# A change to a kernel

A Trainium2 kernel in raw Bass. Each change is traced through the code before it is run; then its result is given, and at the end why.

## The inputs

From the reference program:

~~~python
D_MODEL = 1024
BATCH = 1
SEQ = 256
DEPTH = 2
N_META = 16
D_CONV = 512
CONV_A_WIDTH = 3
DN_HEADS = 4
DN_HEAD_DIM = 128
DN_DIM = DN_HEADS * DN_HEAD_DIM
DN_CONV_WIDTH = 4
DN_CHUNK = 64
D_MIX = D_CONV + DN_DIM
IN_DIM = 3 * D_CONV + 4 * DN_DIM + 2 * DN_HEADS
SWA_HEADS = 16
SWA_KV_HEADS = 4
SWA_HEAD_DIM = 64
SWA_WINDOW = 128
SWA_BLOCK = 128
D_FF = 2816
FFN_CONV_WIDTH = 3
EPS = 1e-6
N_EVEN = (DEPTH + 1) // 2
N_ODD = DEPTH // 2
N_HEADS = 16
HEAD_DIM = D_MODEL // N_HEADS
D_FF_2 = 4 * D_MODEL
N_MIXERS = 2
N_A_LAYERS = (DEPTH + 1) // 2
N_B_LAYERS = DEPTH // 2
NUM_BUCKETS = 32
MAX_DISTANCE = 128
MOBA_BLOCK = 256
MOBA_TOPK = 3
MOBA_Q_CHUNK = 64
DSA_Q_LORA = 256
DSA_KV_LORA = 256
IDX_HEADS = 8
IDX_DIM = 64
DSA_TOPK_MAX = 256
DSA_Q_CHUNK = 128
DSA_IN_DIM = DSA_Q_LORA + DSA_KV_LORA + IDX_DIM + IDX_HEADS
NEG = -1e30
_drawn_inputs = setup_inputs
def setup_inputs(seed=0):
    out = dict(first_inputs(seed))
    for name, value in second_inputs(seed + 1).items():
        if name != "x":
            out[name + "_2"] = value
    return out
def setup_inputs(seed=0):
    import zlib
    import numpy as np
    out = dict(_drawn_inputs(seed))
    spreads = {}
    factors = {'swa_q_norm_w': 5.555,
     'swa_k_norm_w': 5.458,
     'swa_sinks': 8.0,
     'dsa_g_q_2': 3.002,
     'dsa_g_kv_2': 4.969}
    for name, (base, spread) in spreads.items():
        noise = np.random.default_rng([zlib.crc32(name.encode()), seed]).standard_normal(out[name].shape)
        drawn = base * np.exp(spread * noise) if base else spread * noise
        out[name] = __import__('jax').numpy.asarray(drawn.astype(out[name].dtype))
    for name, factor in factors.items():
        out[name] = (out[name] * factor).astype(out[name].dtype)
    return out
~~~

## The kernel

This version passes the check below. Parts that the changes do not touch are left out, as marked.

~~~python
from contextlib import ExitStack
import numpy as np
import concourse.bass as bass
from concourse import mybir
F32 = mybir.dt.float32
F32R = mybir.dt.float32r
ALU = mybir.AluOpType
ACT = mybir.ActivationFunctionType
AX_X = mybir.AxisListType.X
P = 128
D = 1024
KD = D // P
META = 16
SEQ = 256
T = META + SEQ
DFF = 2816
DFF2 = 4096
GATES = DFF // P
# ... lines 19 to 27 left out
LINEARS = (
    ("mix_in", 29, KD, 1, 1), ("mix_out", 8, KD, 1, 1),
    ("up0", 2 * GATES, KD, 1, 1), ("down0", 8, GATES, 2, 1),
    ("swa_in", 12, KD, 1, 1), ("swa_out", 8, KD, 1, 1),
    ("up1", 2 * GATES, KD, 1, 1), ("down1", 8, GATES, 2, 1),
    ("moba_in", 24, KD, 1, 1), ("moba_out", 8, KD, 1, 1),
    ("mlp_up0", DFF2 // P, KD, 1, 1), ("mlp_down0", 8, DFF2 // P, 4, 1),
    ("dsa_in", 6, KD, 1, 1), ("dsa_q", 12, 2, 1, 4), ("dsa_k", 8, 2, 1, 4), ("dsa_v", 2, KD, 1, 1),
    ("dsa_out", 8, KD, 1, 1),
    ("mlp_up1", DFF2 // P, KD, 1, 1), ("mlp_down1", 8, DFF2 // P, 4, 1),
# ... lines 38 to 59 left out
class Linear:
    def __init__(self, name, tiles, chunks, per_tile, per_piece, piece0, tile0):
        self.name, self.tiles, self.chunks = name, tiles, chunks
        self.per_tile, self.per_piece = per_tile, per_piece
        self.piece0, self.tile0 = piece0, tile0
        self.pieces = tiles * per_tile // per_piece
        self.width = chunks * per_piece // per_tile * P
def plan():
    out, piece, tile = {}, 0, 0
    for name, tiles, chunks, per_tile, per_piece in LINEARS:
        out[name] = Linear(name, tiles, chunks, per_tile, per_piece, piece, tile)
        piece += out[name].pieces
        tile += tiles
    return out, piece
LIN, NPIECES = plan()
WIDTHS = [lin.width for lin in LIN.values() for _ in range(lin.pieces)]
IN_UP = 3
def build(nc, x_t, weights, params_d, consts_d, rel_scratch, out_t):
    ctx = ExitStack()
    with ctx:
        sems = {}
        def S(name):
            if name not in sems:
                sems[name] = ctx.enter_context(nc.semaphore(name))
            return sems[name]
        base = (nc.sbuf_base + 31) // 32 * 32
        words = (nc.sbuf_usable_end - base) // 4 // 8 * 8
        ctx.enter_context(nc.sbuf_tensor("slab", [P, words], F32))
        top, where = [0], {}
        def place(at, name, shape, dt=F32):
            n = 1
            for s in shape[1:]:
                n *= s
            assert at + n <= words, (name, at + n, words)
            return nc.alloc_sbuf_tensor_at(name, shape, dt, offset=base + 4 * at), at + (n + 7) // 8 * 8
        def sb(name, shape, dt=F32):
            at = top[0]
            t, top[0] = place(at, name, shape, dt)
            where[t.name] = at
            return t
        raw = sb("raw", [P, RING, SLOT])
# ... lines 101 to 108 stand in the diff
        cst = sb("cst", [P, NCONST])
        rstd = sb("rstd", [P, T])
        std = sb("std", [P, T])
        sq = sb("sq", [P, T])
        acc = sb("acc", [P, T])
        eps = sb("eps", [P, 2])
        gb = sb("gb", [P, 2, IN_UP + T])
        cb = sb("cb", [P, 2, T])
        sg = sb("sg", [P, 2, T])
        vr = sb("vr", [P, 2, T])
        av = sb("av", [P, 2, T])
        small = sb("small", [P, 64])
        relv = sb("relv", [HEADS, VLEN])
        u_at = top[0]
# ... lines 123 to 129 stand in the diff
                t, at = place(at, name, shape)
                out.append(t)
            assert at <= u_end, (specs[-1][0], at, u_end)
            return out
        def sb_alias(name, shape, over):
            return place(where[over.name], name, shape)[0]
        def C(name, n=P):
            a, w = CONST_AT[name]
            return cst[0:n, a:a + w]
        def prm_col(name, j=0, n=P):
            a = PARAM_AT[name][0] + j
            return prm[0:n, a:a + 1] if isinstance(a, int) else prm[0:n, bass.ds(a, 1)]
        bank = [ctx.enter_context(nc.psum_tensor(f"bank{i}", [P, 512], F32)) for i in range(8)]
        ident = C("ident")
        block = ctx.enter_context(nc.Block())
        landed = [S(f"landed{i}") for i in range(RING)]
        hi_ready = S("hi_ready")
        lo_ready = S("lo_ready")
        piece_used = S("piece_used")
        evac_done = S("evac_done")
        x_hi_ready, x_lo_ready = S("x_hi_ready"), S("x_lo_ready")
        y_hi_ready, y_lo_ready = S("y_hi_ready"), S("y_lo_ready")
        a_ready, a_hi_ready, a_lo_ready = S("a_ready"), S("a_hi_ready"), S("a_lo_ready")
        acc_done, ms_done, std_done, rstd_done = (S("acc_done"), S("ms_done"), S("std_done"),
                                                  S("rstd_done"))
        loaded = S("loaded")
        part_loaded = [S(f"part_loaded{i}") for i in range(KD // 2)]
        eps_set = S("eps_set")
        dve_own, act_own, pool_own = S("dve_own"), S("act_own"), S("pool_own")
        out_done = S("out_done")
        NORMS = {"mix_in": 0, "up0": 1, "swa_in": 2, "up1": 3, "moba_in": 4, "mlp_up0": 5,
                 "dsa_in": 6, "mlp_up1": 7, "final": 8}
        Y0 = {"mix_out": 0, "swa_out": 8, "moba_out": 16, "dsa_q": 24, "dsa_out": 28}
        A0 = {"down0": 0, "down1": GATES, "mlp_down0": 2 * GATES,
              "mlp_down1": 2 * GATES + DFF2 // P}
        PAIR0 = {"up0": 0, "up1": GATES}
        PART0 = {"dsa_q": 0, "dsa_k": 9}
        ACT0 = {"up0": 0, "up1": GATES, "mlp_up0": 2 * GATES, "mlp_up1": 2 * GATES + DFF2 // P}
        NORM_W = {"mix_in": ("attn_w", 0), "up0": ("ffn_w", 0), "swa_in": ("attn_w", 8),
                  "up1": ("ffn_w", 8), "moba_in": ("ln_attn", 0), "mlp_up0": ("ln_mlp", 0),
                  "dsa_in": ("ln_attn", 8), "mlp_up1": ("ln_mlp", 8)}
        RESID = {"mix_out": "up0", "down0": "swa_in", "swa_out": "up1", "down1": "moba_in",
                 "moba_out": "mlp_up0", "mlp_down0": "dsa_in", "dsa_out": "mlp_up1",
                 "mlp_down1": "final"}
        ORDER = [name for name, *_ in LINEARS]
# ... lines 175 to 181 stand in the diff
            if name == "swa_out" or (name == "up1" and t % 2 == 0):
                return META - LAG, SEQ + LAG
            return (META, SEQ) if name in SECOND or name in ("up1", "down1") else (0, T)
# ... lines 185 to 191 stand in the diff
                return m2[:, c, 0, :], m2[:, c, 1, :]
            if name == "dsa_k":
                c += 2
# ... lines 195 to 201 stand in the diff
            return g % RING, g // RING + 1 + i * (step // RING)
        fin = sb_alias("fin", [P, KD, SEQ], y_hi)
        last_sq = sb_alias("last_sq", [P, SEQ], cb)
        f_std, f_rec = small[:, 0:2], small[:, 2:4]
        F_GROUPS = ((0, 3), (3, 3), (6, 1), (7, 1))
        def act_round(act, g, i=0, step=RING):
            if g >= END_PIECE:
                return
            slot, turn = at_piece(g, i, step)
            act.wait_ge(landed[slot], 16 * (g // RING + 1) + i * (16 * step // RING))
            if g >= RING:
                act.wait_ge(piece_used, g - RING + 1 + i * step)
            nc.scalar.activation(w_hi[:, slot, 0:WIDTHS[g]], raw[:, slot, 0:WIDTHS[g]],
                                 ACT.Copy).then_inc(hi_ready, 1)
        def dve_rest(dve, g, i=0, step=RING):
            if g >= END_PIECE:
                return
            slot, _ = at_piece(g, i, step)
            dve.wait_ge(hi_ready, g + 1 + i * step)
            nc.vector.tensor_tensor(w_lo[:, slot, 0:WIDTHS[g]], raw[:, slot, 0:WIDTHS[g]],
                                    w_hi[:, slot, 0:WIDTHS[g]].bitcast(F32),
                                    ALU.subtract).then_inc(lo_ready, 1)
        def wait_tile(eng, lin, t, i=0, step=0):
            if lin.per_piece > 1 and t % lin.per_piece < lin.per_piece - 1:
                inner = PART0[lin.name] + t // lin.per_piece * (lin.per_piece - 1) + t % lin.per_piece + 1
                eng.wait_ge(S("part_done"), inner)
                return
            pieces = (t // lin.per_piece + 1) * lin.per_tile
            eng.wait_ge(piece_used, lin.piece0 + pieces + i * (step * lin.per_tile // lin.per_piece))
        def tile_bank(lin, t):
            if lin is LIN["mix_in"] and t >= Q0:
                return bank[t % 2]
            if lin in (LIN["swa_in"], LIN["moba_in"]):
                return bank[(lin.tile0 + t) % 2]
            return bank[(lin.tile0 + t) % BANKS]
        def pe_tile(pe, lin, t, i=0, step=0, ready=None, part=None):
            a, n = cols(lin.name, t)
            out = tile_bank(lin, t)[:, 0:n]
            pair = tile_bank(lin, t)[:, 0:2 * n] if merged(lin, t) else None
            part = part or (0, lin.chunks)
            if part[0] == 0 and lin.tile0 + t >= BANKS:
                two = lin in (LIN["swa_in"], LIN["moba_in"]) or (lin is LIN["mix_in"] and t >= Q0)
                behind = 2 if two else BANKS
                pe.wait_ge(evac_done, lin.tile0 + t - behind + 1 + i * step)
# ... lines 246 to 268 left out
        def norm_sum(pe, name):
            k = NORMS[name]
            a, n = (META, SEQ) if name in SECOND or name == "final" else (0, T)
# ... lines 272 to 274 left out
        def pe_linear(pe, name, tiles=None):
# ... lines 276 to 278 left out
                if name in NORMS:
                    pe.wait_ge(x_lo_ready, 8 * NORMS[name] + c + 1)
                elif name in A0:
                    pe.wait_ge(a_lo_ready, A0[name] + c + 1)
                elif name == "dsa_k":
                    pe.wait_ge(y_lo_ready, Y0["dsa_q"] + 2 + c + 1)
                else:
                    pe.wait_ge(y_lo_ready, Y0[name] + c + 1)
            begun, chunk = {"mix_out": (3, MIX_EARLY), "swa_out": (2, SWA_EARLY), "moba_out": (3, MOBA_EARLY),
                            "dsa_out": (3, DSA_EARLY)}.get(name, (0, 0))
            for t in range(begun):
                pe_tile(pe, lin, t, ready=ready if t == 0 else None, part=(chunk, KD))
            for t in range(begun, min(4, tiles)):
                pe_tile(pe, lin, t, ready=ready if t == 0 else None)
                if t == 0 and name in NORMS:
                    norm_sum(pe, name)
            rounds = tiles // 4 - 1
            if lin.per_piece == 1 and rounds > 0:
                with pe.Fori(0, rounds) as i:
                    for t in range(4):
                        pe_tile(pe, lin, 4 + t, i, 4)
                rest = range(4 * (rounds + 1), tiles)
            else:
                rest = range(4, tiles)
            for t in rest:
                pe_tile(pe, lin, t)
        def act_std(act, name):
            k = NORMS[name]
            n = SEQ if name in SECOND or name == "final" else T
            act.wait_ge(ms_done, k + 1)
            nc.scalar.activation(std[:, 0:n], bank[4][:, 0:n], ACT.Sqrt, bias=eps[:, 0:1],
                                 scale=1.0 / D).then_inc(std_done, 1)
        def dve_rstd(dve, name):
            k = NORMS[name]
            n = SEQ if name in SECOND or name == "final" else T
            dve.wait_ge(std_done, k + 1)
            nc.vector.reciprocal(rstd[:, 0:n], std[:, 0:n]).then_inc(rstd_done, 1)
            dve.wait_ge(rstd_done, k + 1)
        def norm_w(name, c):
# ... lines 318 to 329 stand in the diff
            pool_count[0] += 1
            ins.then_inc(pool_own, 1)
            pool.wait_ge(pool_own, pool_count[0])
        def pool_squares(pool, c, last):
            if c == 0:
                ins = nc.gpsimd.tensor_tensor(acc[:], h[:, c, :], h[:, c, :], ALU.mult)
            else:
                pool_link(pool, nc.gpsimd.tensor_tensor(sq[:], h[:, c, :], h[:, c, :], ALU.mult))
                ins = nc.gpsimd.tensor_tensor(acc[:], acc[:], sq[:], ALU.add)
            if c == last:
                ins.then_inc(acc_done, 1)
            else:
                pool_link(pool, ins)
        dve_count, act_count = [0], [0]
        def dve_link(dve, ins):
            dve_count[0] += 1
            ins.then_inc(dve_own, 1)
            dve.wait_ge(dve_own, dve_count[0])
        def act_link(act, ins):
            act_count[0] += 1
            ins.then_inc(act_own, 1)
            act.wait_ge(act_own, act_count[0])
        def dve_resid(dve, name):
            lin = LIN[name]
            nxt = RESID[name]
            a, n = cols(name)
            for t in range(lin.tiles):
                short = lin.per_tile == 1
                if not short:
                    for q in range(lin.per_tile):
                        dve_rest(dve, lin.piece0 + t * lin.per_tile + q + AHEAD)
                wait_tile(dve, lin, t)
                if merged(lin, t):
                    dve_link(dve, nc.vector.tensor_tensor(h[:, t, a:a + n], tile_bank(lin, t)[:, n:2 * n],
                                                          h[:, t, a:a + n], ALU.add))
                nc.vector.tensor_tensor(h[:, t, a:a + n], tile_bank(lin, t)[:, 0:n], h[:, t, a:a + n],
                                        ALU.add).then_inc(evac_done, 1)
                if short and t < lin.tiles - 1:
                    dve_rest(dve, lin.piece0 + t + AHEAD)
# ... lines 369 to 374 left out
        def act_resid(act, name):
            lin = LIN[name]
            for t in range(lin.tiles):
# ... lines 378 to 380 left out
                act.wait_ge(evac_done, lin.tile0 + t + 1)
                if RESID[name] != "final":
                    act_x_hi(act, RESID[name], t)
                else:
                    if t == KD - 1:
                        nc.scalar.activation(last_sq[:], h[:, t, META:T], ACT.Square).then_inc(S("last_squared"), 1)
                    nc.scalar.activation(fin[:, t, :], h[:, t, META:T], ACT.Copy,
# ... lines 388 to 390 left out
        def pool_resid(pool, name):
            lin = LIN[name]
            for t in range(lin.tiles - (RESID[name] == "final")):
                pool.wait_ge(evac_done, lin.tile0 + t + 1)
# ... lines 395 to 408 left out
        def dve_gated(dve, name):
            lin = LIN[name]
            p0 = PAIR0[name]
            a0 = ACT0[name]
            c0 = cols(name, 1)[0]
            def product(j, i):
                dve.wait_ge(S("silu_done"), p0 + j + 1 + 2 * i)
                dve.wait_ge(evac_done, lin.tile0 + 2 * j + 2 + 4 * i)
                nc.vector.tensor_tensor(av[:, j % 2, c0:], sg[:, j % 2, c0:], vr[:, j % 2, c0:],
# ... lines 418 to 423 left out
            def slot_a(j, i):
# ... lines 425 to 431 left out
                nc.vector.tensor_tensor(gb[:, j % 2, IN_UP + g0:], tile_bank(lin, 2 * j)[:, 0:n], rstd[:, g0:],
                                        ALU.mult).then_inc(evac_done, 1)
            def slot_b(j, i):
# ... lines 435 to 437 left out
                nc.vector.scalar_tensor_tensor(out=cb[:, j % 2, c0:], in0=g[:, IN_UP - 1 + c0:IN_UP - 1 + T],
                                               scalar=conv_w(name, 1, j + 2 * i), in1=cb[:, j % 2, c0:],
                                               op0=ALU.mult, op1=ALU.add).then_inc(S("tap2_done"), 1)
                wait_tile(dve, lin, 2 * j + 1, i, 4)
                nc.vector.tensor_tensor(vr[:, j % 2, c0:], tile_bank(lin, 2 * j + 1)[:, 0:T - c0], rstd[:, c0:],
                                        ALU.mult).then_inc(evac_done, 1)
                dve.wait_ge(S("tap2_done"), p0 + j + 1 + 2 * i)
                nc.vector.scalar_tensor_tensor(out=cb[:, j % 2, c0:], in0=g[:, IN_UP - 2 + c0:IN_UP - 2 + T],
                                               scalar=conv_w(name, 0, j + 2 * i), in1=cb[:, j % 2, c0:],
                                               op0=ALU.mult, op1=ALU.add).then_inc(S("conv_done"), 1)
# ... lines 448 to 452 left out
        def act_gated(act, name):
            lin = LIN[name]
            p0 = PAIR0[name]
            a0 = ACT0[name]
            c0 = cols(name, 1)[0]
            def high(j, i):
                act.wait_ge(a_ready, p0 + j + 1 + 2 * i)
                nc.scalar.activation(a2[:, j + 2 * i, 0, c0:], av[:, j % 2, c0:],
                                     ACT.Copy).then_inc(a_hi_ready, 1)
# ... lines 462 to 467 left out
            def slot_b(j, i):
                act_round(act, lin.piece0 + 2 * j + 1 + AHEAD, i, 4)
                act.wait_ge(evac_done, lin.tile0 + 2 * j + 1 + 4 * i)
                nc.scalar.activation(cb[:, j % 2, c0:], gb[:, j % 2, IN_UP + c0:], ACT.Copy,
# ... lines 472 to 474 left out
            def silu(j, i):
                act.wait_ge(S("conv_done"), p0 + j + 1 + 2 * i)
                nc.scalar.activation(sg[:, j % 2, c0:], cb[:, j % 2, c0:],
# ... lines 478 to 492 left out
        state, _ = place(xm_at, "state", [P, 2, 4, P])
        oT = place(where[y_hi.name] + 4 * T, "oT", [P, 4, T])[0]
        rr, at = place(where[y_lo.name] + 4 * T, "rr", [P, 512])
        vn, _ = place(at, "vn", [P, 512])
# ... lines 497 to 546 left out
        def dve_mix(dve, name):
# ... lines 548 to 550 left out
            def evict(t, dst, n=P):
                wait_tile(dve, lin, t)
                nc.vector.tensor_tensor(dst, tile_bank(lin, t)[0:n, 0:T], rstd[0:n, :],
# ... lines 554 to 558 left out
            def conv(u, between=None):
                g = gb[:, u % 2, :]
                dve.wait_ge(S("mix_tap3"), u + 1)
                for tap, done in ((2, S("mix_tap2")), (1, S("mix_tap1")), (0, S("mix_conv"))):
                    nc.vector.scalar_tensor_tensor(
                        out=cb[:, u % 2, :], in0=g[:, tap:tap + T], scalar=dn_w(tap, u),
                        in1=cb[:, u % 2, :], op0=ALU.mult, op1=ALU.add).then_inc(done, 1)
# ... lines 566 to 574 left out
            def gate_in(j):
                evict(GLU0 + 3 * j, vr[:, 0, :])
            def gate_val(j):
                evict(GLU0 + 3 * j + 1, vr[:, 1, :])
            def gate_conv(j):
                dve.wait_ge(S("glu_tap"), j + 1)
                for tap in (1, 0):
                    dve_link(dve, nc.vector.scalar_tensor_tensor(
                        out=cb[:, j % 2, :], in0=gb[:, j % 2, 1 + tap:1 + tap + T],
                        scalar=prm_col("conv_a", tap * 4 + j), in1=cb[:, j % 2, :],
                        op0=ALU.mult, op1=ALU.add))
            def gate_out(j):
                t = GLU0 + 3 * j + 2
                evict(t, sg[:, 0, :])
                dve.wait_ge(evac_done, lin.tile0 + t + 1)
                nc.vector.tensor_tensor(av[:, j % 2, :], cb[:, j % 2, :], sg[:, 0, :],
# ... lines 591 to 643 left out
            def state_of(n):
# ... lines 645 to 647 left out
                for hd in range(4):
# ... lines 649 to 651 left out
                    else:
                        ins = nc.vector.scalar_tensor_tensor(
                            out=state[:, n, hd, :], in0=state[:, n - 1, hd, :], scalar=glast[:, n, hd:hd + 1],
                            in1=SU[:, hs], op0=ALU.mult, op1=ALU.add)
                ins.then_inc(S("state_ready"), 1)
            def residual(n):
# ... lines 658 to 660 left out
                for hd in range(4):
                    hs = slice(hd * P, (hd + 1) * P)
                    ins = nc.vector.scalar_tensor_tensor(
                        out=rr[0:c, hs], in0=KS[0:c, hs], scalar=negc[0:c, n, hd:hd + 1],
                        in1=bv[0:c, n, hs], op0=ALU.mult, op1=ALU.add)
# ... lines 666 to 702 left out
            dve.wait_ge(evac_done, lin.tile0 + BA + 1)
            nc.vector.tensor_scalar(g3[0:4, :], braw[0:4, :], prm_col("dt_bias", 0, 4), 0.0, ALU.add,
# ... lines 705 to 711 left out
            nc.vector.tensor_tensor(relv[:], bank[7][0:HEADS, 0:VLEN], C("future", HEADS),
                                    ALU.add).then_inc(S("rel_ready"), 1)
# ... lines 714 to 719 left out
            dve_link(dve, nc.vector.tensor_tensor(g3[0:4, :], g3[0:4, :], g2[0:4, :], ALU.add))
            dve_link(dve, nc.vector.tensor_scalar(g3[0:4, :], g3[0:4, :], small[0:4, 0:1], -1.0,
                                                  ALU.mult, ALU.mult))
            for t0, c in CH:
                nc.vector.tensor_tensor_scan(ba[0:4, t0:t0 + c], C("ones", 4)[:, 0:1].to_broadcast([4, c]),
                                             g3[0:4, t0:t0 + c], 0.0, ALU.mult,
                                             ALU.add).then_inc(S("rows_ready"), 1)
# ... lines 727 to 821 left out
        def act_mix(act, name):
# ... lines 823 to 825 left out
            def tap3(u):
                act.wait_ge(evac_done, lin.tile0 + CONV_TILES[u] + 1)
                if u > 1:
                    act.wait_ge(S("mix_silu"), u - 1)
                nc.scalar.activation(cb[:, u % 2, :], gb[:, u % 2, IN_UP:], ACT.Copy,
                                     scale=dn_w(3, u)).then_inc(S("mix_tap3"), 1)
            def silu(u):
                f = CONV_ROWS[u]
                act.wait_ge(S("mix_conv"), u + 1)
                nc.scalar.activation(qkv[:, f, :], cb[:, u % 2, :], ACT.Silu).then_inc(S("mix_silu"), 1)
            def glu_tap(j):
# ... lines 837 to 839 left out
                nc.scalar.activation(cb[:, j % 2, :], gb[:, j % 2, IN_UP:], ACT.Copy,
                                     scale=prm_col("conv_a", 8 + j)).then_inc(S("glu_tap"), 1)
            def rows(dst, banks, n, count, factor):
                c = CH[n][1]
                act.wait_ge(S("rows_done"), count)
                for hd in range(4):
                    hs = slice(hd * P, (hd + 1) * P)
                    ins = nc.scalar.activation(dst[0:c, n, hs], banks[n][0:c, hs], ACT.Copy,
                                               scale=cexp[0:c, n, factor + hd:factor + hd + 1])
                ins.then_inc(S("rows_read"), 1)
            def x_rows(n):
                c = CH[n][1]
                act.wait_ge(p_done[n], 1)
                nc.scalar.activation(xm_of(n)[0:c, 0:4 * c], INV[n][0:c, 0:4 * c],
                                     ACT.Copy).then_inc(p_ready[n], 1)
            def p_copy(level, n):
                c = CH[n][1]
                act.wait_ge(p_done[n], level)
                if n:
                    if level < 7:
                        for r in HALVES:
                            ins = nc.scalar.activation(quarter(p_of(n)[r, 0:4 * c], level, r.start // 64, 0),
                                                       packed_half(INV[n][r, 0:2 * c], level, r.start // 64), ACT.Copy)
                    else:
                        ins = nc.scalar.activation(half(p_of(n)[64:128, 0:4 * c], 7, 0),
                                                   packed(INV[n][64:128, 0:2 * c], 7), ACT.Copy)
                    ins.then_inc(p_ready[n], 1)
                    return
                nc.scalar.activation(half(p_of(n)[0:c, 0:4 * c], level, 0), packed(INV[n][0:c, 0:2 * c], level),
                                     ACT.Copy).then_inc(p_ready[n], 1)
# ... lines 870 to 876 left out
            def new_values(n):
# ... lines 878 to 881 left out
                nc.scalar.activation(vn[0:c, :], VN[0:c, :], ACT.Copy).then_inc(S("vn_ready"), 1)
            def outputs(n):
# ... lines 884 to 886 left out
                nc.scalar.activation(oT[:, :, t0:t0 + c], o, ACT.Copy).then_inc(S("o_ready"), 1)
# ... lines 888 to 910 left out
            act.wait_ge(evac_done, lin.tile0 + BA + 1)
# ... lines 912 to 922 left out
            act_link(act, nc.scalar.activation(colsb[0:META, 0, :], cols_ps[0:META, 0, 0:4], ACT.Copy))
            act_link(act, nc.scalar.activation(colsb[:, 1:3, :], cols_ps[:, 1:3, 0:4], ACT.Copy))
# ... lines 925 to 951 left out
            for k in range(4):
                act.wait_ge(evac_done, lin.tile0 + Z_TILES[k] + 1)
# ... lines 954 to 1015 left out
            for n, (t0, c) in enumerate(CH):
                act.wait_ge(S("on_out"), n + 1)
                nc.scalar.activation(y_hi[:, 4:8, t0:t0 + c], zs[:, :, t0:t0 + c], ACT.Copy).then_inc(
                    *((S("on_hi"), 1) if n < 2 else (y_hi_ready, 4)))
        def y_high(act, name, c, y, count, a=0, n=T):
            act.wait_ge(S("y_ready"), count)
            nc.scalar.activation(y_hi[:, c, a:a + n], y, ACT.Copy).then_inc(y_hi_ready, 1)
        def pool_mix(pool, name):
# ... lines 1024 to 1034 left out
            def glu(j):
                pool.wait_ge(evac_done, LIN[name].tile0 + GLU0 + 3 * j + 2)
                nc.gpsimd.tensor_tensor(gb[:, j % 2, IN_UP:], vr[:, 0, :], vr[:, 1, :],
# ... lines 1038 to 1086 left out
        def pe_mix(pe, name):
# ... lines 1088 to 1249 left out
            pe.wait_ge(evac_done, lin.tile0 + 9)
# ... lines 1251 to 1358 left out
            pe.wait_ge(evac_done, lin.tile0 + GLU0 + 11)
# ... lines 1360 to 1363 left out
        class Pairs:
            def __init__(self, name, y, wa, wb, first, extra, q, k, v, bias_a, bias_b, scale, tiles,
# ... lines 1366 to 1375 left out
                self.s = {k: S(f"pair_{k}") for k, _ in signals}
                self.before = {k: paired.get(k, 0) for k, _ in signals}
# ... lines 1378 to 1427 left out
        def pair_reduce(dve, at, p):
            for j in range(2):
# ... lines 1430 to 1437 left out
                for (x, c0, w), src, bias in zip(at.parts(), (0, at.wa), (at.bias_a(u), at.bias_b(u))):
                    nc.vector.tensor_tensor_reduce(
                        out=at.slot(u)[:, c0:c0 + w], in0=at.score_bank(u)[:, src:src + w], in1=bias,
                        scale=at.scale(u, x), scalar=GONE if at.extra else -GONE, op0=ALU.add,
# ... lines 1442 to 1468 left out
        def pair_low(dve, at, p):
            dve.wait_ge(y_hi_ready, Y0[at.y] + p + 1)
            nc.vector.tensor_tensor(y_lo[:, p, META:T], at.out(p)[:, 0:SEQ],
# ... lines 1472 to 1484 left out
        def pair_copies(act, at, p):
            for j in range(2):
                at.wait(act, "turned", 2 * p + j + 1)
                nc.scalar.activation(at.pt[:, p % 2, j, :], TURN_BANKS[j][:, 0:3 * P],
                                     ACT.Copy).then_inc(at.s["pt"], 1)
        def pair_high(act, at, p):
            at.wait(act, "o", p + 1)
            nc.scalar.activation(y_hi[:, p, META:T], at.out(p)[:, 0:SEQ], ACT.Copy).then_inc(y_hi_ready, 1)
# ... lines 1493 to 1512 left out
        SWA0 = LIN["swa_in"].tile0
# ... lines 1514 to 1517 left out
        def dve_swa(dve, name):
            lin = LIN[name]
            def tile(t):
                wait_tile(dve, lin, t)
                nc.vector.tensor_tensor(qs[:, SWA_AT[t], :], tile_bank(lin, t)[:, 0:T], rstd[:],
# ... lines 1523 to 1563 left out
            def meta_norm():
                dve.wait_ge(S("meta_act"), 2)
                dve_link(dve, nc.vector.tensor_reduce(mst[:, 2, :], heads, AX_X, ALU.add))
                dve_link(dve, nc.vector.tensor_tensor(mst[:, 2, :], mst[:, 2, :], mst[:, 1, :], ALU.add))
# ... lines 1568 to 1592 left out
        def act_swa(act, name):
            lin = LIN[name]
            def squares_mean(t):
                act.wait_ge(S("rq_sum"), t + 1)
                nc.scalar.activation(msm[:, 2 * t:2 * t + 2], bank[7][0:META, 64 + 2 * t:66 + 2 * t], ACT.Copy,
                                     bias=EPS, scale=1.0 / HD).then_inc(S("ms_ready"), 1)
                nc.scalar.activation(msv[:, 4 * t:4 * t + 4], bank[7][:, 4 * t:4 * t + 4], ACT.Copy, bias=EPS,
# ... lines 1600 to 1611 left out
            nc.scalar.activation(vrow[:].rearrange("p c v -> p (c v)"), bank[6][:],
                                 ACT.Copy).then_inc(S("swa_act"), 1)
            act.wait_ge(S("swa_pe"), 5)
            act.wait_ge(S("swa_zeroed"), 5)
            for j in range(2):
                nc.scalar.activation(vmbd[HD * j:HD * j + META, :, HD * j:HD * (j + 1)],
                                     bank[5][HD * j:HD * j + META, 0:2 * P].rearrange("p (f v) -> p f v", f=2)[
                                         :, :, HD * j:HD * (j + 1)], ACT.Copy).then_inc(S("swa_act"), 1)
            act_round(act, lin.piece0 + 5 + AHEAD)
            for p in range(SWA_STEPS):
                if p:
                    pair_copies(act, swa, p - 1)
                    act.wait_ge(S("firsts_turned"), p)
                    nc.scalar.activation(ptx[:, (p - 1) % 2, :], bank[7][:, 2 * P:4 * P],
                                         ACT.Copy).then_inc(S("firsts_copied"), 1)
# ... lines 1627 to 1643 left out
                if p == 7:
                    act.wait_ge(S("meta_pe"), 2)
                    nc.scalar.activation(ptm[:], META_OUT[:, 0:P], ACT.Copy).then_inc(S("meta_act"), 1)
                    act.wait_ge(S("meta_pe"), 3)
                    nc.scalar.activation(y_hi[:, :, 0:META],
                                         META_OUT[:, P:2 * P].rearrange("p (t q) -> p t q", q=META),
                                         ACT.Copy).then_inc(S("meta_act"), 1)
# ... lines 1651 to 1781 left out
        qm, vrow_m, sm_m, pt_m, st_m = U([
            ("qm", [P, 24, SEQ]), ("vrow_m", [P, 2, D]), ("sm_m", [P, 4, 3 * P]),
# ... lines 1784 to 1793 left out
        def load_bias(act, dst, u0, n, done):
            act.dma_start(dst[:, u0:u0 + n, :], bass.AP(rel_scratch.tensor, P - 1 + u0 * P * VLEN,
                                                        [[VLEN - 1, P], [P * VLEN, n], [1, 2 * P]])
                          ).then_inc(done, 16)
        def dve_moba(dve, name):
            lin = LIN[name]
            def tile(t):
                wait_tile(dve, lin, t)
                dst, n = qm[:, 8 * (t % 3) + t // 3, :], SEQ
                if t % 3 == 0:
                    nc.vector.scalar_tensor_tensor(out=dst, in0=tile_bank(lin, t)[:, 0:n],
                                                   scalar=HD ** -0.5, in1=rstd[:, 0:n], op0=ALU.mult,
                                                   op1=ALU.mult).then_inc(evac_done, 1)
                else:
                    nc.vector.tensor_tensor(dst, tile_bank(lin, t)[:, 0:n], rstd[:, 0:n],
# ... lines 1809 to 1832 left out
        def act_moba(act, name):
# ... lines 1834 to 1840 left out
            for p in range(HEADS // 2):
# ... lines 1842 to 1846 left out
                nc.scalar.activation(vrow_m[:, :, p * P:(p + 1) * P],
                                     bank[7][:, 0:SEQ].rearrange("p (c k) -> p c k", c=2),
                                     ACT.Copy).then_inc(S("mv_ready"), 1)
# ... lines 1850 to 1857 left out
        def pe_moba(pe, name):
            lin = LIN[name]
            out = LIN["moba_out"]
            def value_turn(p):
                pe.wait_ge(evac_done, lin.tile0 + 3 * p + 3)
                if p:
                    pe.wait_ge(S("mv_ready"), p)
                for c in range(2):
                    tr = nc.tensor.transpose(bank[7][:, c * P:(c + 1) * P],
                                             qm[:, 16 + p, c * P:(c + 1) * P], ident)
                tr.then_inc(S("mv_turned"), 1)
            def early(c):
                pe.wait_ge(y_lo_ready, Y0["moba_out"] + c + 1)
            pe_linear(pe, name, 3)
            for p in range(HEADS // 2):
                t = 3 * p + 3
                pe.wait_ge(evac_done, lin.tile0 + 3 * p + 2)
                pair_scores(pe, moba, p)
                value_turn(p)
                if t < lin.tiles:
                    pe_tile(pe, lin, t)
                    pe_tile(pe, lin, t + 1)
                    pair_turn(pe, moba, p)
                    pe_tile(pe, lin, t + 2)
                    pe.wait_ge(S("mv_ready"), p + 1)
                    pair_values(pe, moba, p)
                else:
                    pe_tile(pe, out, 0, ready=early, part=(0, MOBA_EARLY))
                    moba.wait(pe, "max", 2 * HEADS)
                    pe_tile(pe, out, 1, part=(0, MOBA_EARLY))
                    pair_turn(pe, moba, p)
                    pe_tile(pe, out, 2, part=(0, 4))
                    pe.wait_ge(S("mv_ready"), p + 1)
                    pair_values(pe, moba, p)
                    pe_tile(pe, out, 2, part=(4, MOBA_EARLY))
        def mlp_rounds(eng, lin, slot):
            for t in range(4):
                slot(t, 0)
            with eng.Fori(0, lin.tiles // 4 - 1) as i:
                for t in range(4, 8):
# ... lines 1898 to 1903 stand in the diff
                                        m2[:, t + 4 * i, 0, :].bitcast(F32),
                                        ALU.subtract).then_inc(a_lo_ready, 1)
            def slot(t, i):
# ... lines 1907 to 1930 stand in the diff
                                     ACT.Square).then_inc(a_hi_ready, 1)
            mlp_rounds(act, lin, slot)
            squares(lin.tiles - 1, 0)
        (ds_, qq, kk, vrow_d, bias_d, sm_d, pt_d, st_d) = U([
            ("ds_", [P, 6, SEQ]), ("qq", [P, 12, SEQ]), ("kk", [P, 8, SEQ]), ("vrow_d", [P, 2, D]),
            ("bias_d", [P, HEADS, 2 * P]), ("sm_d", [P, 6, 3 * P]), ("pt_d", [P, 2, 2, 3 * P]),
            ("st_d", [P, HEADS, 8])], u_at)
        sm_at = u_at + 26 * SEQ + 2 * D + HEADS * 2 * P
        sqd, _ = place(sm_at + 18 * P, "sqd", [P, 4, SEQ])
        rl, _ = place(sm_at, "rl", [P, 4, 3 * P])
        score = sb_alias("score", [P, 3 * P], vr)
        pick = place(where[av.name], "pick", [P, 3 * P], F32R)[0]
        ident_r = place(where[sg.name], "ident_r", [P, P], F32R)[0]
        head_w = small[:, 8:24]
        top8 = small[:, 24:40]
        c_std, c_rec = small[:, 40:44], small[:, 44:48]
        DSA_EARLY = 5
        dsa = Pairs(
            "dsa", "dsa_out", 2 * P, P, 0, 0,
            lambda p, r, g: qq[r, p, P * g:P * (g + 1)],
            lambda p, r, g: kk[r, p, 0:P * (g + 1)],
            lambda p, j, chunk: vrow_d[:, chunk, (2 * p + j) * HD:(2 * p + j + 1) * HD],
            lambda u: bias_d[:, u, :], lambda u: bias_d[:, u, P:2 * P], lambda u, x: -1.0,
            (sm_d, pt_d, st_d), 6, ((bank[0], bank[1]), (bank[2], bank[3])), (bank[6], bank[7]), True)
        def dve_dsa(dve, name):
            lin, q, k, v = LIN[name], LIN["dsa_q"], LIN["dsa_k"], LIN["dsa_v"]
            def reciprocals(g):
                dve.wait_ge(S("c_std_ready"), g + 1)
                nc.vector.reciprocal(c_rec[:, 2 * g:2 * g + 2],
                                     c_std[:, 2 * g:2 * g + 2]).then_inc(S("c_rec_ready"), 1)
            def normed(g):
                dve.wait_ge(S("c_spread"), g + 1)
                for f in (2 * g, 2 * g + 1):
                    nc.vector.scalar_tensor_tensor(
                        out=ds_[:, f, :], in0=ds_[:, f, :], scalar=prm_col("g_kv" if g else "g_q", f % 2),
                        in1=bank[5 - g][:, 0:SEQ], op0=ALU.mult, op1=ALU.mult).then_inc(S("c_ready"), 1)
            def low(g):
                for f in (2 * g, 2 * g + 1):
# ... lines 1969 to 1973 left out
            for t in range(6):
# ... lines 1975 to 1978 left out
                nc.vector.tensor_tensor(ds_[:, t, :], tile_bank(lin, t)[:, 0:SEQ], rstd[:, 0:SEQ],
# ... lines 1980 to 1982 left out
                if t == 4:
                    dve.wait_ge(evac_done, lin.tile0 + 2)
# ... lines 1985 to 1988 left out
            for t in range(4):
                wait_tile(dve, q, t)
                nc.vector.tensor_copy(qq[:, 8 + t, :], tile_bank(q, t)[:, 0:SEQ]).then_inc(evac_done, 1)
# ... lines 1992 to 1999 left out
            for hd in range(8):
                dve.wait_ge(S("relu_done"), hd + 1)
                for x, (c0, w, w0) in enumerate(groups):
# ... lines 2003 to 2005 left out
                    nc.vector.scalar_tensor_tensor(
                        out=score[:, c0:c0 + w], in0=rl[:, hd % 4, c0:c0 + w],
                        scalar=head_w[:, w0 + hd:w0 + hd + 1], in1=prev, op0=ALU.mult,
                        op1=ALU.add).then_inc(S("score_done"), 1)
            dve_rest(dve, v.piece0)
            for r in range(TOPK // 8):
                if r == 0:
                    dve_rest(dve, v.piece0 + 1)
                for x, (c0, w, _) in enumerate(groups):
# ... lines 2015 to 2019 left out
                for x, (c0, w, _) in enumerate(groups):
# ... lines 2021 to 2037 left out
        def act_dsa(act, name):
# ... lines 2039 to 2043 left out
            def high(g):
                for f in (2 * g, 2 * g + 1):
                    act.wait_ge(S("c_ready"), f + 1)
                    nc.scalar.activation(y_hi[:, f, META:T], ds_[:, f, :], ACT.Copy).then_inc(y_hi_ready, 1)
            def keep(lin, t, dst, scale=1.0):
                wait_tile(act, lin, t)
                nc.scalar.activation(dst, tile_bank(lin, t)[:, 0:SEQ], ACT.Copy,
# ... lines 2051 to 2074 left out
            act.wait_ge(evac_done, q.tile0 + 4)
# ... lines 2076 to 2094 left out
            for b in range(4):
                ins = nc.scalar.activation(vrow_d[:, b // 2, 512 * (b % 2):512 * (b % 2 + 1)], bank[4 + b][:],
                                           ACT.Copy)
# ... lines 2098 to 2106 left out
        def pool_dsa(pool, name):
            lin = LIN[name]
            for f in range(4):
                pool.wait_ge(evac_done, lin.tile0 + f + 1)
                nc.gpsimd.tensor_tensor(sqd[:, f, :], ds_[:, f, :], ds_[:, f, :],
                                        ALU.mult).then_inc(S("sqd_ready"), 1)
        def pe_dsa(pe, name):
# ... lines 2114 to 2152 left out
            pe.wait_ge(evac_done, lin.tile0 + 6)
# ... lines 2154 to 2160 left out
            pe.wait_ge(evac_done, q.tile0 + 4)
# ... lines 2162 to 2192 left out
            pe.wait_ge(evac_done, k.tile0 + 8)
# ... lines 2194 to 2197 left out
            pe.wait_ge(evac_done, v.tile0 + 2)
# ... lines 2199 to 2216 left out
        def dve_final(dve):
            dve.wait_ge(std_done, NORMS["final"] + 1)
            nc.vector.reciprocal(f_rec, f_std).then_inc(rstd_done, 1)
            dve.wait_ge(S("fin_scaled"), KD)
            dve.wait_ge(S("f_spread"), 1)
            for c, n in F_GROUPS:
                nc.vector.tensor_tensor(fin[:, c:c + n, :], fin[:, c:c + n, :],
                                        bank[6][:, 0:SEQ].unsqueeze(1).to_broadcast([P, n, SEQ]),
# ... lines 2225 to 2241 left out
        for nm in ORDER:
# ... lines 2243 to 2252 left out
            elif nm in ("mlp_up0", "mlp_up1"):
# ... lines 2254 to 2261 left out
        def _(sp):
# ... lines 2263 to 2268 left out
            for name in ORDER:
                lin = LIN[name]
                g = lin.piece0
                if lin is LIN["mix_in"]:
                    load(lin, g)
                    for c in range(0, KD, 2):
# ... lines 2275 to 2305 left out
        def _(act):
# ... lines 2307 to 2309 left out
            for c in range(KD):
# ... lines 2311 to 2314 left out
            for c in range(KD):
# ... lines 2316 to 2320 left out
        def _(dve):
# ... lines 2322 to 2326 left out
            for c in range(KD):
# ... lines 2328 to 2331 left out
            dve.wait_ge(S("x_squared"), KD)
            dve_link(dve, nc.vector.tensor_tensor(sqb[:, 0:4, :], sqb[:, 0:4, :], sqb[:, 4:8, :], ALU.add))
            dve_link(dve, nc.vector.tensor_tensor(sqb[:, 0:2, :], sqb[:, 0:2, :], sqb[:, 2:4, :], ALU.add))
            nc.vector.tensor_tensor(acc[:], sqb[:, 0, :], sqb[:, 1, :], ALU.add).then_inc(acc_done, 1)
# ... lines 2336 to 2340 left out
        def _(pe):
# ... lines 2342 to 2345 left out
        def _(pool):
            for name in ORDER:
                SECTIONS["pool"][name](pool, name)
def rel_bucket(dist):
# ... lines 2350 to 2353 left out
    return np.where(dist < exact, dist, np.minimum(large, BUCKETS - 1))
def constants():
# ... lines 2356 to 2383 left out
    put("future", np.broadcast_to(np.where(dist < 0, NEG, 0.0)[None, :], (HEADS, VLEN)))
    for name, q0, n in (("swa1", META + P, T), ("swa0", META, META + P)):
        rel = q0 + np.arange(P)[:, None] - np.arange(n)[None, :]
        keep = (np.arange(n)[None, :] < META) | ((rel >= 0) & (rel < P))
        put(name, np.where(keep, 0.0, NEG))
    m = np.arange(META)
    put("meta", np.where(m[:, None] >= m[None, :], 0.0, NEG))
    put("causal", np.where(np.arange(2 * P)[None, :] <= P + np.arange(P)[:, None], 0.0, NEG))
    return out
def blocks(w, name):
    lin = LIN[name]
# ... lines 2395 to 2405 left out
def lay_out(a):
# ... lines 2407 to 2430 left out
    qkv_w = a["moba_w_qkv_2"][0].reshape(D, 3, KD, P).transpose(0, 2, 1, 3)
# ... lines 2432 to 2466 left out
    x_t = np.ascontiguousarray(h0.T).reshape(KD, P, T)
    return x_t, weights, prm
def kernel(**inputs):
# ... lines 2470 to 2478 left out
    out = nc.dram_tensor("out", (KD, P, SEQ), F32, kind="ExternalOutput").ap()
    build(nc, ap["x_t"], {k: ap[f"w_{k}"] for k in weights}, ap["prm"], ap["cst"], rel, out)
    r = run_bass_kernel_spmd(nc, [arrays], core_ids=[0])
    return r.results[0]["out"].reshape(D, SEQ).T[None]
~~~

## The check

Each version is built for the chip and then run in the instruction-level simulator with its race detector on. The run must end, and the outputs must be finite and agree with the reference within bounds. A version can fail by a data race, a semaphore race, a deadlock, NaN or inf, wrong values, a read of memory that it has not written, or a refusal by the build. The simulator fills memory that was never written with NaN and refuses most reads of bytes that still belong to an earlier tile.

## Change 1, to the kernel above

~~~diff
--- before.py
+++ after.py
@@ -101,8 +101,7 @@
         w_hi = sb("w_hi", [P, RING, SLOT], F32R)
         w_lo = sb("w_lo", [P, RING, SLOT], F32R)
         h = sb("h", [P, KD, T])
-        x_hi = sb("x_hi", [P, KD, T], F32R)
-        x_lo = sb("x_lo", [P, KD, T], F32R)
+        x2 = sb("x2", [P, KD, 2, T], F32R)
         y_hi = sb("y_hi", [P, KD, T], F32R)
         y_lo = sb("y_lo", [P, KD, T], F32R)
         prm = sb("prm", [P, NPARAM])
@@ -123,7 +122,6 @@
         u_end = words
         a2, _ = place(u_at, "a2", [P, GATES, 2, T], F32R)
         m2, _ = place(u_at, "m2", [P, DFF2 // P, 2, SEQ], F32R)
-        x2, _ = place(where[x_hi.name], "x2", [P, 2, KD, T], F32R)
         def U(specs, at):
             out = []
             for name, shape in specs:
@@ -175,7 +173,7 @@
         END_PIECE = LIN[ORDER[-1]].piece0 + LIN[ORDER[-1]].pieces
         SECOND = set(name for name, *_ in LINEARS[8:])
         LAG = 2
-        MERGED = ("down1", "mlp_down0", "mlp_down1")
+        MERGED = ("down1", "mlp_down0", "mlp_down1", "mlp_up0", "mlp_up1")
         def merged(lin, t):
             return lin.name in MERGED and (lin.name not in RESID or t < lin.tiles - 1)
         def cols(name, t=0):
@@ -185,7 +183,7 @@
         def inputs(name, c, t=0):
             a, n = cols(name, t)
             if name in NORMS:
-                return x_hi[:, c, a:a + n], x_lo[:, c, a:a + n]
+                return x2[:, c, 0, a:a + n], x2[:, c, 1, a:a + n]
             if name in ("down0", "down1"):
                 return a2[:, c, 0, a:a + n], a2[:, c, 1, a:a + n]
             if name in ("mlp_down0", "mlp_down1"):
@@ -195,7 +193,7 @@
             return y_hi[:, c, a:a + n], y_lo[:, c, a:a + n]
         def both_parts(name, c):
             if name in NORMS:
-                return x2[:, :, c, META:T]
+                return x2[:, c, :, META:T]
             return a2[:, c, :, META:T] if name == "down1" else m2[:, c, :, :]
         def at_piece(g, i=0, step=0):
             assert step % RING == 0
@@ -318,12 +316,12 @@
             p, j = NORM_W[name]
             return prm_col(p, j + c)
         def act_x_hi(act, name, c):
-            nc.scalar.activation(x_hi[:, c, :], h[:, c, :], ACT.Copy,
+            nc.scalar.activation(x2[:, c, 0, :], h[:, c, :], ACT.Copy,
                                  scale=norm_w(name, c)).then_inc(x_hi_ready, 1)
         def dve_x_lo(dve, name, c):
             dve.wait_ge(x_hi_ready, 8 * NORMS[name] + c + 1)
-            nc.vector.scalar_tensor_tensor(out=x_lo[:, c, :], in0=h[:, c, :], scalar=norm_w(name, c),
-                                           in1=x_hi[:, c, :].bitcast(F32), op0=ALU.mult,
+            nc.vector.scalar_tensor_tensor(out=x2[:, c, 1, :], in0=h[:, c, :], scalar=norm_w(name, c),
+                                           in1=x2[:, c, 0, :].bitcast(F32), op0=ALU.mult,
                                            op1=ALU.subtract).then_inc(x_lo_ready, 1)
         pool_count = [0]
         def pool_link(pool, ins):
@@ -1898,6 +1896,7 @@
                     slot(t, i)
         def dve_mlp(dve, name):
             lin = LIN[name]
+            u0 = ACT0[name] - ACT0["mlp_up0"]
             def low(t, i):
                 dve.wait_ge(a_hi_ready, ACT0[name] + t + 1 + 4 * i)
                 nc.vector.tensor_tensor(m2[:, t + 4 * i, 1, :], av[:, t % 2, 0:SEQ],
@@ -1907,24 +1906,31 @@
                 dve_rest(dve, lin.piece0 + t + AHEAD, i, 4)
                 if t == 0:
                     dve_rstd(dve, name)
-                wait_tile(dve, lin, t, i, 4)
-                nc.vector.scalar_tensor_tensor(out=vr[:, t % 2, 0:SEQ], in0=tile_bank(lin, t)[:, 0:SEQ],
-                                               scalar=0.0, in1=rstd[:, 0:SEQ], op0=ALU.max,
-                                               op1=ALU.mult).then_inc(evac_done, 1)
+                dve.wait_ge(S("half_ready"), u0 + t + 1 + 4 * i)
+                nc.vector.tensor_tensor(cb[:, t % 2, 0:SEQ], tile_bank(lin, t)[:, 0:SEQ], cb[:, t % 2, 0:SEQ],
+                                        ALU.add).then_inc(evac_done, 1)
                 if t:
                     low(t - 1, i)
+                dve.wait_ge(evac_done, lin.tile0 + t + 1 + 4 * i)
+                nc.vector.scalar_tensor_tensor(out=vr[:, t % 2, 0:SEQ], in0=cb[:, t % 2, 0:SEQ],
+                                               scalar=0.0, in1=rstd[:, 0:SEQ], op0=ALU.max,
+                                               op1=ALU.mult).then_inc(S("relu_ready"), 1)
             mlp_rounds(dve, lin, slot)
             low(lin.tiles - 1, 0)
         def act_mlp(act, name):
             lin = LIN[name]
+            u0 = ACT0[name] - ACT0["mlp_up0"]
             def slot(t, i):
                 act_round(act, lin.piece0 + t + AHEAD, i, 4)
                 if t == 0:
                     act_std(act, name)
                 else:
                     squares(t - 1, i)
+                wait_tile(act, lin, t, i, 4)
+                nc.scalar.activation(cb[:, t % 2, 0:SEQ], tile_bank(lin, t)[:, SEQ:2 * SEQ],
+                                     ACT.Copy).then_inc(S("half_ready"), 1)
             def squares(t, i):
-                act.wait_ge(evac_done, lin.tile0 + t + 1 + 4 * i)
+                act.wait_ge(S("relu_ready"), u0 + t + 1 + 4 * i)
                 nc.scalar.activation(av[:, t % 2, 0:SEQ], vr[:, t % 2, 0:SEQ],
                                      ACT.Square).then_inc(S("mlp_sq"), 1)
                 nc.scalar.activation(m2[:, t + 4 * i, 0, :], vr[:, t % 2, 0:SEQ],
~~~

### Trace

1. Hunks in order.
 - `x_hi` and `x_lo` ([P, KD, T] each) become one `x2` [P, KD, 2, T], F32R; the old alias `x2` [P, 2, KD, T] goes.
 - `MERGED` gains `mlp_up0` and `mlp_up1`, changing their PSUM output width.
 - `inputs` and `both_parts` index the new `x2`.
 - `act_x_hi` and `dve_x_lo` write `x2[:, c, 0, :]` and `x2[:, c, 1, :]`.
 - `dve_mlp`: new `u0`, wait on `half_ready`, add of bank and `cb` into `cb`, then ReLU from `cb`, with `relu_ready`.
 - `act_mlp`: copy of the bank's upper half into `cb`, with `half_ready`; `squares` waits on `relu_ready`.

2. Space and layout. Two tensors of 8·272 words become one of 8·2·272 = 4352 words. Both old sizes are multiples of 8, so later addresses do not move. Chunk c now has hi at word 544c and lo at 544c+272. `inputs`, both writers and the bitcast read agree on index 0 for hi and 1 for lo. Left-out lines might still name `x_hi` or `x_lo`, for instance where `xm_at` is set; they are not printed, so nothing rests on them. Every printed use has been converted.

3. Is the merged operand the right one? For `mlp_up0`, `cols` gives (META, SEQ) = (16, 256), since it is in `SECOND`. `both_parts` gives `x2[:, c, :, 16:272]`: two runs of 256, 272 words apart, hi then lo. This has the shape of `a2[:, c, :, META:T]` used for `down1`. The output `tile_bank(lin, t)[:, 0:2 * n]` is 512 fp32, exactly one 2 KiB bank, within the Trainium skill's limit of one bank per matmul on its PSUM page. `merged` is true for all 32 tiles, as neither name is in `RESID`. The upper half therefore needs adding on every tile, and the new code does it unconditionally. The matmul issue in lines 246 to 268 is left out; the same path already serves `down1` and the mlp downs.

4. Can PE read lo before it is written? Merging makes lo part of the moving operand. The printed ready code for NORMS waits `x_lo_ready, 8 * NORMS[name] + c + 1`, and `dve_x_lo` first waits for the matching `x_hi_ready`. That one wait covers both halves of chunk c, including the 16 skipped columns between the two runs. Later tiles follow on PE.

5. First trip, t = 0, `mlp_up0`, u0 = 0. ACT does its round, then `act_std` (needs `ms_done`). PE calls `norm_sum` right after tile 0 without needing its evacuation, so no cycle. ACT then waits `piece_used` through `wait_tile` and copies bank columns 256:512 into `cb[:, 0, 0:256]`, raising `half_ready` to 1. DVE finishes `dve_rstd`, waits for 1, adds columns 0:256 and raises `evac_done` to tile0+1. It waits for that same value before reading `cb`. That wait is needed because the DVE drain is not a visibility fence; it is present. ReLU writes `vr[0]` and raises `relu_ready` to 1.

6. Second trip, t = 1. ACT `squares(0)` waits `relu_ready` 1, writes `av[0]` and `m2[0]`, raising `a_hi_ready`; then it copies tile 1 into `cb[1]`, `half_ready` 2. DVE waits 2, adds, and `low(0)` waits `a_hi_ready` ACT0+1, already on its way. ReLU gives `relu_ready` 2. Is there a ring? ACT's copy of t needs ReLU t−1; DVE's ReLU t needs the copy of t and squares t−1. All edges point backward in t, so none.

7. Middle trip: Fori i = 2, t = 5 is tile 13. ACT `squares(4, 2)` waits 4+1+8 = 13, the count after tile 12's ReLU. The copy makes `half_ready` 14, and DVE waits 5+1+8 = 14. The `evac_done` wait is tile0+14, which this very add supplies. Last trip i = 6, t = 7 is tile 31: waits 32, then `squares(31, 0)` waits 32 and `low(31, 0)` waits ACT0+32. For `mlp_up1`, u0 = ACT0 difference = 32 (DFF2/128), so counts continue at 33. One writer engine per new semaphore among the printed lines.

8. Reuse of `cb[t % 2]`. ACT's copy of tile t overwrites what ReLU t−2 read. Just before, `squares(t - 1)` waited for ReLU t−1, and DVE is strict FIFO, so t−2 has finished. At t = 0 of `mlp_up1` the final `squares(31)` of the earlier linear closed the last reads. The last older printed users of `cb` before `mlp_up0`, the gated convolutions, end in ACT's own silu and precede the MoBA residual chain. `last_sq` over `cb` is written in `mlp_down1`, after `squares(31)` and after an `evac_done` of that linear.

9. Reuse of `vr` and `av`. ReLU t overwrites `vr[t % 2]`, read by squares t−2. `low(t - 1)` stands before it and waits for `a_hi_ready` of t−1, a later ACT instruction than both reads. `av[t % 2]` is rewritten by squares t after `relu_ready` t+1; that ReLU follows `low(t - 1)` on DVE, hence also `low(t - 2)`. The reorder of ReLU behind `low` strengthens this.

10. PSUM. Could ACT and DVE touch one bank together? DVE reads tile t's bank only after `half_ready`, raised on completion of ACT's read of it; ACT's following read is of the next tile. PE rewrites the bank only after `evac_done`, raised by the DVE add, which follows ACT's read. Thus moving `evac_done` to the add still releases both halves. ACT's `wait_tile` also orders its read after the tile's last piece.

11. Operands. The DVE add takes one PSUM and one SBUF tensor, fp32, in place over identical ranges; one PSUM input is legal. The ReLU has two SBUF inputs both starting at partition 0. ACT reading PSUM fp32 is legal. The arithmetic max(lower + upper, 0)·rstd restores the merged sum.

12. Weighing. No fault is found in the printed lines. The riskiest new access is ACT's copy into `cb` with the split bank read; `act.wait_ge(S("relu_ready"), ...)` in `squares` closes the overwrite, and `dve.wait_ge(S("half_ready"), ...)` closes the bank and the read. Residual doubt lies in unprinted users of the removed names. The forecast is a pass.

Verdict before the run: it passes the check (chance of passing: 85 in 100).

### Result

The version passed the check.

## Why change 1 passed

A near version read memory that it had not written, or went out of bounds:

~~~text
RuntimeError: Attempt to read data for sbuf tensor x2_73 (id: 31) accessed memory that's potentially conflicting with
  - x_hi_53 (line 94, 
~~~

From that version to this one:

~~~diff
--- before.py
+++ after.py
@@ -102,6 +102,5 @@
         w_lo = sb("w_lo", [P, RING, SLOT], F32R)
         h = sb("h", [P, KD, T])
-        x_hi = sb("x_hi", [P, KD, T], F32R)
-        x_lo = sb("x_lo", [P, KD, T], F32R)
+        x2 = sb("x2", [P, KD, 2, T], F32R)
         y_hi = sb("y_hi", [P, KD, T], F32R)
         y_lo = sb("y_lo", [P, KD, T], F32R)
@@ -124,5 +123,4 @@
         a2, _ = place(u_at, "a2", [P, GATES, 2, T], F32R)
         m2, _ = place(u_at, "m2", [P, DFF2 // P, 2, SEQ], F32R)
-        x2, _ = place(where[x_hi.name], "x2", [P, 2, KD, T], F32R)
         def U(specs, at):
             out = []
@@ -186,5 +184,5 @@
             a, n = cols(name, t)
             if name in NORMS:
-                return x_hi[:, c, a:a + n], x_lo[:, c, a:a + n]
+                return x2[:, c, 0, a:a + n], x2[:, c, 1, a:a + n]
             if name in ("down0", "down1"):
                 return a2[:, c, 0, a:a + n], a2[:, c, 1, a:a + n]
@@ -196,5 +194,5 @@
         def both_parts(name, c):
             if name in NORMS:
-                return x2[:, :, c, META:T]
+                return x2[:, c, :, META:T]
             return a2[:, c, :, META:T] if name == "down1" else m2[:, c, :, :]
         def at_piece(g, i=0, step=0):
@@ -319,10 +317,10 @@
             return prm_col(p, j + c)
         def act_x_hi(act, name, c):
-            nc.scalar.activation(x_hi[:, c, :], h[:, c, :], ACT.Copy,
+            nc.scalar.activation(x2[:, c, 0, :], h[:, c, :], ACT.Copy,
                                  scale=norm_w(name, c)).then_inc(x_hi_ready, 1)
         def dve_x_lo(dve, name, c):
             dve.wait_ge(x_hi_ready, 8 * NORMS[name] + c + 1)
-            nc.vector.scalar_tensor_tensor(out=x_lo[:, c, :], in0=h[:, c, :], scalar=norm_w(name, c),
-                                           in1=x_hi[:, c, :].bitcast(F32), op0=ALU.mult,
+            nc.vector.scalar_tensor_tensor(out=x2[:, c, 1, :], in0=h[:, c, :], scalar=norm_w(name, c),
+                                           in1=x2[:, c, 0, :].bitcast(F32), op0=ALU.mult,
                                            op1=ALU.subtract).then_inc(x_lo_ready, 1)
         pool_count = [0]
~~~

The weak point is the PE read that merging adds. Putting `"mlp_up0", "mlp_up1"` into `MERGED` sends these NORMS linears, likely in the left-out lines of `pe_tile`, through `both_parts`, which takes hi and lo in one operand. In the near version that operand is `x2[:, :, c, META:T]`, where `x2` is a second tensor placed at `where[x_hi.name]`; the bytes are written as `x_hi` and `x_lo`. The message names this pair: a read for `x2_73` conflicting with `x_hi_53`.

The addresses were right: each half is 8·272 = 2176 words, a multiple of 8, so `x_lo` follows `x_hi` directly. What decides is ownership, a rule of the check: most reads of bytes that still belong to an earlier tile are refused.

The passing version declares `x2 = sb("x2", [P, KD, 2, T], F32R)`, and `act_x_hi` and `dve_x_lo` write `x2[:, c, 0, :]` and `x2[:, c, 1, :]`. Writer and reader then share one tensor, and `x_lo_ready` orders the read after both halves.

The alias also stood in the kernel before the change. There `MERGED` held only `down1`, `mlp_down0` and `mlp_down1`, none of them in `NORMS`, so that branch was not reached.

On a chip. No chip run of this version is shown, and a pass in the simulator leaves that open.

The trace in hindsight. Steps 2 and 4 came nearest to deciding it: step 2 found that both writers and the reader use the new `x2`, and step 4 closed the order with `x_lo_ready`. Neither says that a read through a separate alias would be refused, so the tensor's identity was checked as layout only. No step's conclusion is false, but step 6's "All edges point backward in t" is not exact: DVE's ReLU of t waits for ACT's copy of the same t, and there is no ring because that copy needs no ReLU later than t−1. Step 12 calls a different access the riskiest and leaves the `x2` operand out of its ranking. Steps 2 and 3 rested on left-out lines: unprinted users of `x_hi` and `x_lo`, and the matmul issue. The pass settles, in the simulator, that no remaining user of the removed names breaks the build and that the merged issue gives acceptable values.

To carry over. When a change makes an aliased SBUF view live as an operand, check that the bytes were written through that same tensor: where they were not, this simulator refuses most reads, even where address and data are right.
